# A change to a kernel

A Trainium2 kernel in raw Bass. Each change is traced through the code before it is run; then its result is given, and at the end why.

## The inputs

From the reference program:

~~~python
D_MODEL = 2048
BATCH = 1
SEQ = 512
DEPTH = 2
N_MIXERS = 2
N_A_LAYERS = (DEPTH + 1) // 2
N_B_LAYERS = DEPTH // 2
EPS = 1e-6
EXPAND = 2
CHUNK = 128
A_WIDTH = EXPAND * D_MODEL
A_GROUPS = 16
A_GROUP_DIM = A_WIDTH // A_GROUPS
B_HEAD_DIM = 128
B_HEADS = D_MODEL // B_HEAD_DIM
B_WIDTH = B_HEADS * B_HEAD_DIM
Q_BLOCK = 128
FORGET_BIAS_MEAN = 3.0
kernel_name = "hybrid_gmlp_fox_interleaved"
_drawn_inputs = setup_inputs
def setup_inputs(seed: int = 0) -> dict:
    key = jax.random.key(seed)
    ks = jax.random.split(key, 13)
    f32 = jnp.float32
    x = jax.random.normal(ks[0], (BATCH, SEQ, D_MODEL), f32)
    a_norm_g = 1.0 + 0.05 * jax.random.normal(ks[1], (N_A_LAYERS, D_MODEL), f32)
    a_w_in = jax.random.normal(ks[2], (N_A_LAYERS, D_MODEL, 3 * A_WIDTH), f32) * D_MODEL ** -0.5
    a_v_norm_g = 1.0 + 0.05 * jax.random.normal(ks[3], (N_A_LAYERS, A_WIDTH), f32)
    a_w_s = jax.random.normal(ks[4], (N_A_LAYERS, A_GROUPS, CHUNK, CHUNK), f32) * CHUNK ** -0.5
    a_b_s = 1.0 + 0.1 * jax.random.normal(ks[5], (N_A_LAYERS, A_GROUPS, CHUNK), f32)
    a_w_out = jax.random.normal(ks[6], (N_A_LAYERS, A_WIDTH, D_MODEL), f32) * A_WIDTH ** -0.5
    b_norm_g = 1.0 + 0.05 * jax.random.normal(ks[7], (N_B_LAYERS, D_MODEL), f32)
    b_w_in = jax.random.normal(ks[8], (N_B_LAYERS, D_MODEL, 4 * B_WIDTH + B_HEADS), f32) * D_MODEL ** -0.5
    b_f_bias = FORGET_BIAS_MEAN + 0.5 * jax.random.normal(ks[9], (N_B_LAYERS, B_HEADS), f32)
    b_q_norm_g = 1.0 + 0.05 * jax.random.normal(ks[10], (N_B_LAYERS, B_HEAD_DIM), f32)
    b_k_norm_g = 1.0 + 0.05 * jax.random.normal(ks[11], (N_B_LAYERS, B_HEAD_DIM), f32)
    b_w_out = jax.random.normal(ks[12], (N_B_LAYERS, B_WIDTH, D_MODEL), f32) * B_WIDTH ** -0.5
    return {"x": x, "a_norm_g": a_norm_g, "a_w_in": a_w_in, "a_v_norm_g": a_v_norm_g,
            "a_w_s": a_w_s, "a_b_s": a_b_s, "a_w_out": a_w_out,
            "b_norm_g": b_norm_g, "b_w_in": b_w_in, "b_f_bias": b_f_bias,
            "b_q_norm_g": b_q_norm_g, "b_k_norm_g": b_k_norm_g, "b_w_out": b_w_out}
def setup_inputs(seed=0):
    import zlib
    import numpy as np
    out = dict(_drawn_inputs(seed))
    spreads = {}
    factors = {'a_v_norm_g': 4.413, 'b_norm_g': 3.763, 'b_q_norm_g': 7.548, 'b_k_norm_g': 8.0}
    for name, (base, spread) in spreads.items():
        noise = np.random.default_rng([zlib.crc32(name.encode()), seed]).standard_normal(out[name].shape)
        drawn = base * np.exp(spread * noise) if base else spread * noise
        out[name] = __import__('jax').numpy.asarray(drawn.astype(out[name].dtype))
    for name, factor in factors.items():
        out[name] = (out[name] * factor).astype(out[name].dtype)
    return out
~~~

## The kernel

This version passes the check below. Parts that the changes do not touch are left out, as marked.

~~~python
from contextlib import ExitStack
import concourse.bass as bass
from concourse import mybir
F32 = mybir.dt.float32
F32R = mybir.dt.float32r
BF16 = mybir.dt.bfloat16
ACT = mybir.ActivationFunctionType
ALU = mybir.AluOpType
AX = mybir.AxisListType
ds = bass.ds
P = 128
EPS = 1e-6
def build_trunk(nc, x, a_norm_g, a_w_in, a_v_norm_g, a_w_s, a_b_s, a_w_out,
                b_norm_g, b_w_in, b_f_bias, b_q_norm_g, b_k_norm_g, b_w_out, out):
    SEQ, D = x.shape[1], x.shape[2]
    NT = SEQ // P
# ... lines 17 to 22 left out
    FB = 512
    HF = SEQ // 2
    NF = D // FB
    KP = KC // 2
    KY = AW // P
    VU = AW // (2 * FB)
    ZU = AW // FB
    NU = VU + ZU
# ... lines 31 to 35 left out
    STEPS = NU * 2 * KP
    B0 = NF * KY
    UB = NU
    KIND = ["qk", "vz", "qk", "vz", "qk", "vz", "vz", "qk"]
# ... lines 40 to 42 left out
    NB_U = len(KIND)
    NUT = UB + NB_U
    HG = 4
# ... lines 46 to 66 left out
    with ExitStack() as ctx:
        base = (nc.sbuf_base + 31) // 32 * 32
        def at(name, offset, shape, dt=F32):
            return nc.alloc_sbuf_tensor_at(name, shape, dt, offset=base + offset)
# ... lines 71 to 78 left out
        raw = at("raw", 114688, [P, 4, 4, FB])
# ... lines 80 to 83 left out
        eU = at("eU", 188416, [P, 2, FB])
        cA = at("cA", 192512, [P, 2, FB])
        zs = at("zs", 180224, [P, 2, 6, HF])
        stage = at("stage", 192512, [P, 3, NT, 2 * P])
        y0 = at("y0", 196608, [P, NT, FB])
        vg_row = at("vg_row", 196608, [P, 2, FB])
        junk_v = at("junk_v", 200704, [P, FB])
        ws_raw = at("ws_raw", 202752, [P, 4, P])
        t2 = at("t2", 204800, [P, 2, FB])
        yhl = at("yhl", 0, [P, KY - 4, 2, SEQ], F32R)
        ytail = at("ytail", 180224, [P, 4, 2, SEQ], F32R)
        w_raw = at("w_raw", 114688, [P, R, FB])
        w_hi = at("w_hi", 147456, [P, R, FB], F32R)
        w_lo = at("w_lo", 163840, [P, R, FB], F32R)
        acc = [at(f"acc{f}", (122880, 131072, 139264, 196608)[f], [P, NT, FB]) for f in range(NF)]
        junk_b = at("junk_b", 192512, [P, 2, FB])
# ... lines 100 to 105 stand in the diff
        f_rows = at("f_rows", 196608, [P, 4, SEQ])
        wf_0, wf_1 = (wf_raw[:, :].rearrange("p (k e h) -> p k e h", e=2, h=H)[:, :, e:e + 1, :] for e in range(2))
        wf_parts = [(wf_0, 1.0), (wf_1, 1.0), (wf_0, -1.0), (wf_sum[:, :, :, :], 1.0)]
        rstd_row, f_lin, f_min, f_abs = (f_rows[0:H, i, :] for i in range(4))
        f_log, f_one, cum_T = rstd_row, f_lin, f_abs
        qkT = at("qkT", 0, [P, HG, 2, SEQ])
        qkT_12 = at("qkT_12", 147456, [P, 2, 2, SEQ])
        qkT_14 = at("qkT_14", 163840, [P, 2, 2, SEQ])
        vz = at("vz", 16384, [P, 2, 2, NT, 2 * HD])
        NBK = NT * (NT + 1) // 2
        probs = at("probs", 32768, [P, 2, NBK * P])
        probs_T = at("probs_T", 43008, [P, 2, NBK * P])
        y_s = at("y_s", 53248, [P, 3, 2, SEQ], F32R)
        y_s3 = at("y_s3", 122880, [P, 2, SEQ], F32R)
        accb = [at(f"accb{f}", (65536, 90112, 74752, 99328)[f], [P, NT, FB]) for f in range(NF)]
        cum_row = at("cum_row", 196608, [P, 2, SEQ])
# ... lines 122 to 152 left out
        hrstd = small("hrstd", [P, NT])
# ... lines 154 to 167 left out
        ps = [ctx.enter_context(nc.psum_tensor(f"ps{i}", [P, 4, 512], F32)) for i in range(2)]
        pP, pX, pY, pR = ps[0][:, 0:2, :], ps[0][:, 2:4, :], ps[1][:, 0:2, :], ps[1][:, 2:4, :]
        pR_c = pR.rearrange("p b (c d) -> p (b c) d", d=GD)
        raw_loaded = [sem(f"raw_loaded{s}") for s in range(4)]
        rawb_loaded = [sem(f"rawb_loaded{s}") for s in range(3)]
# ... lines 173 to 176 left out
        lo1_ready = sem("lo1_ready")
# ... lines 178 to 244 left out
        lo_ready = sem("lo_ready")
# ... lines 246 to 259 left out
        qkT_psum = sem("qkT_psum")
        qkT_out = sem("qkT_out")
        qkT_stored = [sem("qkT_stored0"), sem("qkT_stored1")]
        v_b = sem("v_b")
        tanh_b = sem("tanh_b")
        z_b = sem("z_b")
# ... lines 266 to 290 left out
        lastT_ready = sem("lastT_ready")
        attended = sem("attended")
        yb_ready = sem("yb_ready")
        yT_psum = sem("yT_psum")
        yh_ready = sem("yh_ready")
        yl_ready = sem("yl_ready")
        tile2_used = sem("tile2_used")
        half_done = sem("half_done")
        half_added = sem("half_added")
        out_stored = sem("out_stored")
        block = ctx.enter_context(nc.Block())
        def step_of(u, ph, k):
            return (u * 2 + ph) * KP + k
        def first(u):
            return u == 0 or u == UB
        def halves_before(u):
# ... lines 307 to 318 stand in the diff
            own = u >= UB and KIND[u - UB] == "vz"
            return [(e1v if own else e1, c11_ready, 0, 1), (cA, c21_ready, 2, 1),
                    (eU, c12_ready, 0, 0), (e57v if own else e57, c22_ready, 2, 0)]
        buffers = products_of(0)
        def turns_before(u):
            return 4 * sum(KIND[b] == "vz" and KIND[b - 1] == "qk" for b in range(1, u - UB))
        def stores_before(u):
            return 4 * sum(KIND[b - 1] == "vz" for b in range(1, u - UB))
        def bank_of(h):
            if h % 2 or h == 0:
                pair, n = pR, (h + 1) // 2
            else:
                pair, n = pY, h // 2 - 1
            return pair[:, n % 2, :], pair[:, 1 - n % 2, :]
        def before(h):
            return h - 2 if h >= 3 else h - 1 if h == 1 else None
# ... lines 335 to 344 left out
        def _(sp):
            def load_x(n):
                c = n % KP
                if 3 <= n:
                    sp.wait_ge(x_turned, min(n - 2, KP))
                if n >= KP:
                    sp.wait_ge(sq_ready, (n - KP + 1) * NT)
                sp.dma_start(stage[:, n % 3, :, :], x_t[:, :, c * 2 * P:(c + 1) * 2 * P]).then_inc(x_loaded[n % 3], 16)
            def weights(u, row):
                if u < VU:
                    return a_v[row:row + P, u, :, :]
                if u < NU:
                    return a_uz[row:row + P, :, (u - VU) * FB:(u - VU + 1) * FB]
                g0, g1 = HALVES[u - UB]
                c = (0 if KIND[u - UB] == "qk" else 2 * D) + g0 * FB
                apart = D + (g1 - g0) * FB
                o = max(0, c + 2 * apart - 4 * D)
                return b_w_in[0][row:row + P, c - o:c - o + 2 * apart].rearrange("r (s c) -> r s c", s=2)[:, :, o:o + FB]
            def load_step(u, ph, k):
# ... lines 364 to 370 stand in the diff
                    sp.wait_ge(x_turned, KP + 2 * f + 2)
                    sp.wait_ge(sqb_ready, NT * (f + 1))
                elif g >= 4:
                    sp.wait_ge(lo1_ready, g - 3)
                k1, k2 = weights(u, 2 * k * P), weights(u, (2 * k + 1) * P)
                if ph == 0:
                    sp.dma_start(slot[:, 1:3, :], k1).then_inc(loaded, 16)
                    if first(u):
                        sp.dma_start(slot[:, 0, :], k2[:, 0, :]).then_inc(loaded, 16)
                    else:
                        sp.dma_start(slot[:, 0:4:3, :], k2).then_inc(loaded, 16)
                else:
                    q = u * KP + k
                    sp.dma_start(slot[:, 0:4:3, :], k2).then_inc(loaded, 16)
                    sp.wait_ge(t2_stored[q % 2], (q // 2 + 1) * 16)
                    sp.dma_start(slot[:, 2, :], t2_dram[k, :, :]).then_inc(loaded, 16)
            def load_y(k):
                if k < 2:
                    sp.wait_ge(t2_stored[k], VU * KP * 8 + ZU * KP * 8)
                    if k == 0:
                        for s in range(2):
                            sp.wait_ge(yA_stored[s], (ZU - 2) * 16)
                else:
                    sp.wait_ge(yAl_ready, k - 1)
                if k == KY - 8:
                    for s in range(2):
                        sp.wait_ge(yA_stored[s], (ZU - 1) * 16)
                sp.dma_start(t2[:, k % 2, :], yT_dram[k, :, :]).then_inc(y_loaded[k % 2], 16)
            def load(i):
                f, k = i // KY, K_ORDER[i // KY][i % KY]
                if i >= R:
                    sp.wait_ge(lo_ready, i - R + 1)
                sp.dma_start(w_raw[:, i % R, :], a_out[k * P:(k + 1) * P, f * FB:(f + 1) * FB])\
                    .then_inc(w_loaded[i % R], 16)
            def load2(i):
                p, f, k = i // (2 * NF), i // 2 % NF, i % 2
                row = (2 * p + k) * HD
                if i >= R:
                    sp.wait_ge(lo_ready, B0 + i - R + 1)
                sp.dma_start(w2_raw[:, i % R, :], b_out[row:row + HD, f * FB:(f + 1) * FB])\
                    .then_inc(w_loaded[i % R], 16)
            def load_acc(f):
                sp.wait_ge(step_done, step_of(NUT - 1, 1, f // 2 * 3 + 3))
                sp.dma_start(accb[f][:, :, :], x2_dram[f, :, :, :]).then_inc(accb_loaded[f], 16)
# ... lines 415 to 433 left out
            sp.wait_ge(lo1_ready, STEPS - 3)
# ... lines 435 to 437 left out
            for i in range(R, B0):
                f, k = i // KY, i % KY
                load(i)
                if f == 0 and k + 3 < KY - 4:
                    load_y(k + 3)
                if f == 0 and 12 <= k < 24:
                    if k == 12:
                        sp.wait_ge(lo1_ready, STEPS)
                    t, c = (k - 12) % NT, (k - 12) // NT
                    sp.dma_start(acc[c][:, t, :], x_t[:, t, c * FB:(c + 1) * FB]).then_inc(acc_loaded, 16)
                elif f == 1 and k < NT:
                    if k == 0:
                        sp.wait_ge(yA_psum, 2 * ZU)
                    sp.dma_start(acc[3][:, k, :], x_t[:, k, 3 * FB:4 * FB]).then_inc(acc3_loaded, 16)
                elif f == NF - 1 and k in (24, 26, 28):
                    load_step(UB, 0, (k - 24) // 2)
            for u in range(UB, NUT):
                for ph in range(2):
                    for k in range(KP):
                        if step_of(u, ph, k) >= STEPS + 3:
                            load_step(u, ph, k)
            sp.wait_ge(lo1_ready, STEPS + NB_U * 2 * KP - 2)
            for i in range(R):
                load2(i)
            load_acc(0)
            load_acc(1)
            for i in range(R, 2 * NF * NP):
                load2(i)
                if i == R or i == R + 2:
                    load_acc(2 + (i - R) // 2)
            for f in range(NF):
                for th in range(2):
                    sp.wait_ge(half_added, (NP - 1) * 2 * NF + 2 * f + th + 1)
                    sp.dma_start(out_t[:, 2 * th:2 * th + 2, f * FB:(f + 1) * FB],
                                 accb[f][:, 2 * th:2 * th + 2, :]).then_inc(out_stored, 16)
            sp.wait_ge(out_stored, 16 * 2 * NF)
        @block.gpsimd
        def _(pool):
            pool.memset(ident[:, :], 0.0).then_inc(const_ready, 1)
            pool.memset(ident_b[:, :], 0.0).then_inc(const_ready, 1)
            pool.memset(mask_b[:, :], 0.0).then_inc(const_ready, 1)
# ... lines 479 to 489 left out
            for i in range(VU):
# ... lines 491 to 501 left out
                for b, (buf, done, t0, n1) in enumerate(buffers):
                    g0 = i * 4 + n1 * 2
                    pool.wait_ge(v_gained, 4 * i + b + 1)
                    for t in range(2):
                        pool.dma_start(v_dram[g0:g0 + 2, :, t0 + t, :].rearrange("g p d -> p g d"),
                                       buf[:, t, :].rearrange("p (g d) -> p g d", g=2)).then_inc(v_stored, 16)
# ... lines 508 to 520 left out
            for j in range(ZU):
# ... lines 522 to 525 left out
                for e, buf in enumerate((cA, eU)):
                    pool.dma_start(buf[:, :, :].rearrange("p s (c d) -> p (s c d)", d=GD),
                                   v_dram[2 * j + e, :, :, :].rearrange("p c d -> p (c d)")).then_inc(v_loaded[e], 16)
                if j < ZU - 1:
                    for e, buf in enumerate((cA, y0[:, 0:2, :])):
                        pool.wait_ge(yA_out, 2 * j + e + 1)
                        pool.dma_start(yT_dram[4 * j + 2 * e:4 * j + 2 * e + 2, :, :].rearrange("k p t -> p k t"),
                                       buf if e else buf[:, :, :]).then_inc(yA_stored[e], 16)
# ... lines 534 to 563 left out
            def first_loads(i):
                if i == 0:
                    for s in range(2):
                        pool.wait_ge(qkT_stored[s], 16 * (H - HG))
# ... lines 568 to 572 left out
                elif i == 6:
                    pool.wait_ge(cum_stored, 16)
                    pool.wait_ge(own_stored, 16 * stores_before(NUT))
                    load_cum(0)
                    load_cum(1)
            def store_products(u):
                if u == NUT - 2:
                    pool.wait_ge(vz_stored, 16 * stores_before(u + 1))
                    pool.wait_ge(own_stored, 16 * stores_before(u + 1))
                (gv, gz), n = HALVES[u - UB], stores_before(u + 1) // 2
                z0, z1, v0, v1 = products_of(u)
                pieces = [(v0, 0, v_b, 1), (v1, 0, v_b, 2), (v1, 1, v_b, 2), (z0, 0, z_b, 1), (z0, 1, z_b, 2),
                          (v0, 1, v_b, 2), (z1, 0, z_b, 2), (z1, 1, z_b, 2)]
                for i, ((buf, _, t0, _), t, ready, count) in enumerate(pieces):
                    pool.wait_ge(ready, n + count)
                    if u + 2 < NUT:
                        pool.wait_ge(step_done, step_of(u + 1, 0, 0) + i + 2)
                    else:
# ... lines 591 to 596 stand in the diff
                    if u == NUT - 2:
                        first_loads(i)
            for u in range(UB + 1, NUT):
                b = u - UB
                if KIND[b - 1] == "vz":
                    store_products(u - 1)
                elif KIND[b] == "vz":
                    qk_power(turns_before(u) // 4)
                    for r in range(HG):
                        h = turns_before(u) + r
                        pool.wait_ge(qkT_out, h + 1)
                        for n, g in enumerate(HALVES[b - 1]):
                            pool.dma_start(qkT_dram[HG * g + r, :, n, :], stg[:, r % 2, n, :])\
                                .then_inc(qkT_stored[r % 2], 16)
                if b == 2:
                    pool.wait_ge(cumT_ready, 1)
                    pool.dma_start(cum_dram, cum_T).then_inc(cum_stored, 16)
            pool.wait_ge(step_done, step_of(NUT - 1, 1, 2))
            load_qkT(2)
            pool.wait_ge(step_done, step_of(NUT - 1, 1, 3))
            load_qkT(3)
            pool.wait_ge(step_done, step_of(NUT - 1, 1, 4))
            load_vz(1)
            pool.wait_ge(vz_stored, 16 * stores_before(NUT))
# ... lines 621 to 633 left out
        def _(act):
# ... lines 635 to 639 left out
            def high(u, ph, k):
                g, n = step_of(u, ph, k), width_of(u, ph)
                act.wait_ge(t_ready, g + 1)
                if g == STEPS:
                    act.wait_ge(step_done, STEPS)
                elif g == STEPS + 1:
                    act.wait_ge(tile_used, B0)
# ... lines 647 to 657 left out
            def x_leave(k):
# ... lines 659 to 662 left out
                if k == KP:
                    act.wait_ge(tile_used, B0 - KY + 4)
                c, gain = k % KP, a_gain if k < KP else b_gain
                turned = pX if KP <= k < 2 * KP - 2 else pR
                for e in range(2):
                    ins = act.activation(zs[:, k % 2, 2 + e:5 + e:2, :],
                                         turned[:, e, :].rearrange("p (h t) -> p h t", h=2),
                                         ACT.Copy, scale=gain[:, 2 * c + e:2 * c + e + 1])
                ins.then_inc(z_ready, 1)
            def x_high1(k):
                c = k % KP
                act.wait_ge(z_ready, k + 1)
                if k >= KP:
                    act.wait_ge(tile_used, B0 - KY + 10 + 2 * c + 1)
# ... lines 677 to 680 left out
            def x_high2(k):
# ... lines 682 to 684 left out
                if k >= KP:
                    act.wait_ge(tile_used, B0)
# ... lines 687 to 693 left out
                    act.wait_ge(x1_ready, KP)
                    act.wait_ge(s4_ready, KP)
                else:
                    act.wait_ge(sq_ready, i * NT)
                for t in range(NT):
                    act.activation(junk_x[:, t, :], stage[:, n % 3, t, :], ACT.Square,
                                   accum_out=ssx8[:, t, c:c + 1]).then_inc(sq_ready, 1)
            def middle_leave(u):
                (p1, *_), _, _, (p57, *_) = products_of(u)
                act.wait_ge(m1_done, u + 1)
                if first(u):
                    act.wait_ge(x1_ready, KP if u == 0 else 2 * KP)
                    act.wait_ge(s4_ready, KP if u == 0 else 2 * KP)
                elif u <= VU:
                    act.wait_ge(v_stored, u * 128)
                elif u < NU:
# ... lines 710 to 715 stand in the diff
                    act.wait_ge(own_stored, 16 * stores_before(u + 1))
                    act.wait_ge(cum_stored, 16)
                act.activation(p1[:, :, :], pP, ACT.Copy).then_inc(e1_ready, 1)
                act.wait_ge(m7_done, u + 1)
                act.activation(p57[:, :, :], pX, ACT.Copy).then_inc(e7_ready, 1)
            def end_leave(u):
                act.wait_ge(m6_done, u + 1)
                if u == 0:
                    act.wait_ge(sq_ready, KP * NT)
                if u > UB:
                    act.wait_ge(qkT_psum, turns_before(u + 1))
                    if stores_before(u + 1):
                        act.wait_ge(vz_stored, 16 * stores_before(u + 1))
                act.activation(eU[:, :, :], pP, ACT.Copy).then_inc(eU_ready, 1)
            def v_gate(i, b):
                buf, done, t0, n1 = buffers[b]
# ... lines 732 to 734 left out
                for t in range(2):
                    act.activation(buf[:, t, :], buf[:, t, :], ACT.Gelu_apprx_tanh,
                                   scale=rstd_a[:, t0 + t:t0 + t + 1]).then_inc(v_gelu, 1)
                for t in range(2):
# ... lines 739 to 741 left out
                    act.activation(junk_v[:, :], buf[:, t, :], ACT.Square,
                                   accum_out=vsq[:, t0 + t, 2 * i + n1:2 * i + n1 + 1]).then_inc(vsq_ready, 1)
            def z_gate(j, h):
                z, z_done, t0, _ = buffers[h]
# ... lines 746 to 754 left out
                for t in range(2):
                    ins = act.activation(y0[:, t0 + t, :], z[:, t, :], ACT.Tanh, scale=hrstd_a[:, t0 + t:t0 + t + 1])
                ins.then_inc(tanh_ready, 1)
                act.wait_ge(m_done, VU + j + 1)
                for t in range(2):
                    ins = act.activation(m[:, t, :], m[:, t, :], ACT.Gelu_apprx_tanh,
                                         scale=rstd_a[:, t0 + t:t0 + t + 1])
                ins.then_inc(gelu_ready, 1)
            def v_scale(j, e):
                buf = (cA, eU)[e]
# ... lines 765 to 767 left out
                m = buf[:, :, :].rearrange("p s (c d) -> p (s c) d", d=GD)
                for c in range(NT):
                    ins = act.activation(m[:, c, :], m[:, c, :], ACT.Copy, scale=vrstd[:, c:c + 1])
                ins.then_inc(v_scaled, 1)
# ... lines 772 to 774 left out
            def y_high(k):
                act.wait_ge(y_loaded[k % 2], (k // 2 + 1) * 16)
                if k == 0:
                    act.wait_ge(step_done, STEPS - KP)
                elif k == KC:
                    act.wait_ge(step_done, STEPS)
# ... lines 781 to 843 left out
            def x_square_b(f, t):
# ... lines 845 to 849 left out
                if n == 0:
                    act.wait_ge(tile_used, B0 - KY + 4)
# ... lines 852 to 855 left out
            act.wait_ge(step_done, STEPS - 1)
# ... lines 857 to 860 left out
            for f in range(NF):
                for k in range(KY):
                    if f * KY + k + LEAD < B0:
# ... lines 864 to 895 left out
                elif k < 7:
                    x_square_b(NF - 1, k - 3)
            middle_leave(UB)
            x_high2(KP + 1)
            x_high2(KP + 2)
            for k in range(1, KP):
                high(UB, 1, k)
                if k + 2 < KP:
                    x_high2(KP + k + 2)
            def qk_square(n, u, i):
                buf, done, t0, _ = products_of(u)[i]
                c = 4 * n + QK_ORDER.index(i)
                act.wait_ge(done, u + 1)
                if c == 0:
                    act.wait_ge(rstd_ready, 1)
                if c >= 2:
# ... lines 912 to 919 stand in the diff
                for t in range(2):
                    ins = act.activation(stg[:, c % 2, t, :], buf[:, t, :], ACT.Square,
                                         scale=rstd[:, t0 + t, :])
                ins.then_inc(qk_squares, 1)
            def qk_turned(h):
                act.wait_ge(qkT_psum, h + 1)
                if h % HG < 2:
                    act.wait_ge(qkss_ready, h // HG * 4 + 4)
                if h >= 2:
                    act.wait_ge(qkT_stored[h % 2], 32 * (h // 2))
                if h == 0:
                    act.wait_ge(gain_ready, 1)
                act.activation(stg[:, h % 2, 0, :], pR[:, 0, :], ACT.Copy)
                act.activation(stg[:, h % 2, 1, :], pR[:, 1, :], ACT.Copy, scale=gk_col).then_inc(qkT_out, 1)
            def v_scale_b(u, i):
                buf, done, t0, _ = products_of(u)[2 + i]
                act.wait_ge(done, u + 1)
                for t in range(2):
                    ins = act.activation(buf[:, t, :], buf[:, t, :], ACT.Copy, scale=rstd[:, t0 + t, :])
                ins.then_inc(v_b, 1)
            def z_tanh(u, i):
                buf, done, t0, _ = products_of(u)[i]
                n = stores_before(u + 1) // 4
                act.wait_ge(done, u + 1)
# ... lines 944 to 954 stand in the diff
                    act.wait_ge(consts_loaded, 112)
                elif n == 3:
                    act.wait_ge(wf_sum_low, 1)
                w, sign = wf_parts[n]
                act.activation(wf_hl[:, n, :, 0:2 * H].rearrange("p k (d h) -> p k d h", d=2),
                               w.broadcast_to([P, KP, 2, H]), ACT.Copy, scale=sign).then_inc(wf_hi_ready, 1)
            def forget_exp():
                act.wait_ge(f_step, 4)
                act.activation(f_abs, f_lin, ACT.Abs, bias=fb_col[0:H, :]).then_inc(f_act, 1)
                act.wait_ge(f_act, 1)
                act.activation(f_abs, f_abs, ACT.Exp, scale=-1.0).then_inc(f_act, 1)
            def forget_log():
                act.wait_ge(f_act, 2)
                act.activation(f_abs, f_abs, ACT.Ln, bias=1.0).then_inc(f_act, 1)
            def exps(h):
                s = side_of(h)
                for n, i in enumerate(Q_ROWS[0:3]):
                    p = probs[:, s, row_at[i]:row_at[i] + (i + 1) * P]
                    act.wait_ge(logits, 3 * h + n + 1)
                    act.activation(p, p, ACT.Exp, scale=-1.0, bias=nmin[:, s, i:i + 1],
                                   accum_out=rsum[:, s, i:i + 1]).then_inc(probs_ready, 1)
            def last_exp(h):
# ... lines 977 to 979 left out
                act.activation(p, p, ACT.Exp, scale=-1.0, bias=nmin[:, s, 1:2],
                               accum_out=rsum[:, s, 1:2]).then_inc(last_probs, 1)
            def probs_turned(h):
                one, two = bank_of(h)
                act.wait_ge(probsT_psum, h + 1)
                for b, bank in enumerate((one, two)):
                    ins = act.activation(probs_T[:, side_of(h), b * 4 * P:(b + 1) * 4 * P], bank, ACT.Copy)
                ins.then_inc(probsT_ready, 1)
# ... lines 988 to 998 left out
            for u in range(UB + 1, NUT):
                b = u - UB
                turns = KIND[b] == "vz" and KIND[b - 1] == "qk"
                for ph in range(2):
                    for k in range(KP):
                        high(u, ph, k)
                        if ph == 0:
                            store_t2(u, k)
                            if k == 0:
                                end_leave(u - 1)
                                if u - 1 > UB and KIND[b - 2] == "qk" and KIND[b - 1] == "vz":
                                    qk_turned(turns_before(u) - 1)
# ... lines 1011 to 1018 left out
                            elif k <= 4:
                                if b == 3 and k == 1:
                                    forget_log()
                                qk_square(turns_before(u) // 4, u - 1, QK_ORDER[k - 1])
                        else:
                            if k == 0:
                                middle_leave(u)
                            if turns and 5 <= k:
                                qk_turned(turns_before(u) + k - 5)
# ... lines 1028 to 1031 left out
                            if u == NUT - 1:
# ... lines 1033 to 1047 left out
            def split2(i):
                act.wait_ge(w_loaded[i % R], (B0 + i) // R * 16 + 16)
                if i >= R:
                    act.wait_ge(tile2_used, i - R + 1)
                elif i == 0:
                    act.wait_ge(step_done, step_of(NUT - 1, 1, KP - 1))
                act.activation(w2_hi[:, i % R, :], w2_raw[:, i % R, :], ACT.Copy).then_inc(hi_ready, 1)
            def own_turned(r):
                h = H - HG + r
                act.wait_ge(qkT_psum, h + 1)
                act.activation(qkT_of(h)[:, 0, :], pX[:, 0, :], ACT.Copy)
                act.activation(qkT_of(h)[:, 1, :], pX[:, 1, :], ACT.Copy, scale=gk_col).then_inc(qkT_out, 1)
# ... lines 1060 to 1062 left out
            end_leave(NUT - 1)
            split2(2)
            split2(3)
            for p in range(1, NP + 1):
                e, o, m = 2 * p, 2 * p + 1, 2 * NF * (p - 1)
                for i in range(2 * NF):
# ... lines 1069 to 1078 left out
                    if p == 1 and 2 <= i < 6:
                        qk_square(NP // 2 - 1, NUT - 1, QK_ORDER[i - 2])
# ... lines 1081 to 1094 left out
        def _(pe):
# ... lines 1096 to 1107 left out
            def wait_pR(u):
# ... lines 1109 to 1114 left out
                elif u > UB and turns_before(u) > turns_before(u - 1):
                    pe.wait_ge(qkT_out, turns_before(u))
                else:
                    pe.wait_ge(c11_ready, u)
            def first_half(u, k):
                g, one, end = step_of(u, 0, k), k == 0, k == KP - 1
                pe.wait_ge(lo1_ready, g + 1)
# ... lines 1122 to 1155 left out
            def second_half(u, k):
                last = u == NUT - 1
                g, one, end = step_of(u, 1, k), k == 0, k == KP - 1
                pe.wait_ge(lo1_ready, g + 1)
# ... lines 1160 to 1248 left out
            def tile(i, S, hi, lo, start, stop):
                s = i % R
                pe.wait_ge(lo_ready, i + 1)
# ... lines 1252 to 1296 left out
            def turn_head(h, u, dst):
# ... lines 1298 to 1303 left out
                mm.then_inc(qkT_psum, 1)
# ... lines 1305 to 1329 left out
            def score(h):
# ... lines 1331 to 1335 left out
                if h == 0:
                    pe.wait_ge(c11_ready, NUT)
                elif h == 2:
                    pe.wait_ge(c12_ready, NUT)
# ... lines 1340 to 1417 left out
            for u in range(UB + 1, NUT):
# ... lines 1419 to 1421 left out
                for k in range(KP):
                    second_half(u, k)
                    if KIND[b] == "vz" and KIND[b - 1] == "qk" and 3 <= k < 7:
                        h = turns_before(u) + k - 3
# ... lines 1426 to 1436 left out
            def half_block(p, f, th):
                m = (p * NF + f) * 2 + th
                if m == 0:
                    pe.wait_ge(eU_ready, NUT)
                elif m == 1:
                    pe.wait_ge(c21_ready, NUT)
# ... lines 1443 to 1447 left out
                for k in range(2):
                    n = (p * NF + f) * 2 + k
                    pe.wait_ge(lo_ready, B0 + n + 1)
# ... lines 1451 to 1483 left out
            for p in range(1, NP + 1):
                for i in range(2 * NF):
                    if p < NP:
                        heads(p, i - (p == 1))
                    if i == 0 and 3 <= p < 7:
# ... lines 1489 to 1491 left out
                        turn_head(h, NUT - 1, pX)
                    half_block(p - 1, i // 2, i % 2)
        @block.vector
        def _(dve):
            def sums(u, ph, k):
                g = step_of(u, ph, k)
                m = raw_of(g)
                dve.wait_ge(*raw_wait(g))
                if ph == 0:
                    dve.tensor_tensor(m[:, 0:2, :], m[:, 0:2, :], m[:, 1:3, :], ALU.add).then_inc(t_ready, 1)
                else:
                    dve.tensor_tensor(m[:, 1, :], m[:, 3, :], m[:, 2, :], ALU.add).then_inc(t_ready, 1)
            def sum_t2(u, k):
                g, q = step_of(u, 0, k), u * KP + k
# ... lines 1506 to 1508 left out
                dve.tensor_tensor(t2[:, q % 2, :], raw_of(g)[:, 0, :], raw_of(g)[:, 2, :], ALU.add)\
                    .then_inc(t2_ready, 1)
            def low_halves(u):
                g = step_of(u, 0, 0)
                for i, (done, count) in enumerate(((hi1_half, halves_before(u) + 1), (hi1_ready, g + 1))):
                    r = slice(2 * i, 2 * i + 2)
                    dve.wait_ge(done, count)
                    ins = dve.tensor_tensor(u_lo[:, u_of(g), r, :], raw_of(g)[:, r, :],
                                            u_hi[:, u_of(g), r, :].bitcast(F32), ALU.subtract)
                ins.then_inc(lo1_ready, 1)
            def low(u, ph, k):
                g, n = step_of(u, ph, k), width_of(u, ph)
                dve.wait_ge(hi1_ready, g + 1)
                dve.tensor_tensor(u_lo[:, u_of(g), 0:n, :], raw_of(g)[:, 0:n, :],
                                  u_hi[:, u_of(g), 0:n, :].bitcast(F32), ALU.subtract).then_inc(lo1_ready, 1)
            def x_sums(k):
# ... lines 1525 to 1529 left out
                dve.scalar_tensor_tensor(z2[:, c, 0, :], z[:, 0, :], -1.0, z[:, 5, :], ALU.mult, ALU.subtract)\
                    .then_inc(s2_ready, 1)
                dve.wait_ge(s2_ready, k + 1)
                dve.scalar_tensor_tensor(z2[:, c, 1, :], z[:, 3, :], -1.0, z2[:, c, 0, :], ALU.mult, ALU.subtract)\
                    .then_inc(s4_ready, 1)
                dve.wait_ge(x1h_ready, k + 1)
                if k >= KP:
                    dve.wait_ge(tile_used, B0 - KY + 12 + 2 * min(c, KP - 3))
# ... lines 1538 to 1546 left out
            def x_stats_a():
                dve.wait_ge(sq_ready, KP * NT)
                dve.tensor_reduce(msx_a[:, 0, :], ssx8[:, :, :], AX.X, ALU.add).then_inc(means_ready, 1)
                dve.wait_ge(means_ready, 1)
                dve.tensor_scalar(msx_a[:, 1, :], msx_a[:, 0, :], 1.0 / D, EPS, ALU.mult, ALU.add)\
                    .then_inc(means_ready, 1)
                dve.wait_ge(rstda_ready, 1)
                dve.tensor_scalar(hrstd_a[:, :], rstd_a[:, :], 0.5, None, ALU.mult).then_inc(hrstda_ready, 1)
            def sum_57(u):
                e = products_of(u)[3][0]
                dve.wait_ge(e7_ready, u + 1)
                if first(u):
                    dve.wait_ge(step_done, step_of(u, 1, 0))
                else:
                    dve.wait_ge(m5_done, u if u < UB else u - 1)
                dve.tensor_tensor(e[:, :, :], e[:, :, :], pY, ALU.add).then_inc(e57_ready, 1)
            def sum_11(u):
                e = products_of(u)[0][0]
                dve.wait_ge(e1_ready, u + 1)
                dve.wait_ge(step_done, step_of(u + 1, 0, 0) if first(u) else step_of(u, 1, 0))
                dve.tensor_tensor(e[:, :, :], e[:, :, :], pR, ALU.add).then_inc(c11_ready, 1)
            def sums_end(u):
# ... lines 1569 to 1577 left out
                dve.tensor_tensor(cA[:, :, :], eU[:, :, :], pX, ALU.add).then_inc(c21_ready, 1)
                dve.wait_ge(e57_ready, u + 1)
                dve.scalar_tensor_tensor(e[:, :, :], e[:, :, :], -1.0, eU[:, :, :], ALU.mult, ALU.subtract)\
# ... lines 1581 to 1583 left out
                else:
                    dve.wait_ge(step_done, step_of(u + 1, 0, 0))
                dve.scalar_tensor_tensor(eU[:, :, :], eU[:, :, :], -1.0, pY, ALU.mult, ALU.subtract)\
                    .then_inc(c12_ready, 1)
            def v_gain(i, b):
                buf, _, t0, n1 = buffers[b]
                dve.wait_ge(vg_loaded, i * 16 + 16)
                dve.wait_ge(vsq_ready, (4 * i + b + 1) * 2)
                dve.tensor_tensor(buf[:, :, :], buf[:, :, :], vg_row[:, n1:n1 + 1, :].broadcast_to([P, 2, FB]), ALU.mult)\
                    .then_inc(v_gained, 1)
            def v_stats():
                dve.tensor_reduce(vms[:, 0, :], vsq[:, :, :], AX.X, ALU.add).then_inc(means_ready, 1)
                dve.wait_ge(means_ready, 3)
                dve.tensor_scalar(vms[:, 1, :], vms[:, 0, :], 1.0 / AW, EPS, ALU.mult, ALU.add).then_inc(means_ready, 1)
            def z_silu(j, h):
                t0 = 2 * h
                dve.wait_ge(tanh_ready, 2 * j + h + 1)
                dve.scalar_tensor_tensor(y0[:, t0:t0 + 2, :], y0[:, t0:t0 + 2, :], 1.0, buffers[h][0][:, :, :],
                                         ALU.add, ALU.mult).then_inc(silu_ready, 1)
            def z_times_u(j, h):
                t0 = 2 * h
                dve.wait_ge(silu_ready, 2 * j + h + 1)
                dve.wait_ge(gelu_ready, 2 * j + h + 1)
                for t in range(2):
                    ins = dve.scalar_tensor_tensor(y0[:, t0 + t, :], y0[:, t0 + t, :], hrstd_a[:, t0 + t:t0 + t + 1],
                                                   buffers[2 + h][0][:, t, :], ALU.mult, ALU.mult)
                if h == 1:
                    ins.then_inc(y0_ready, 1)
            def mix_leave(j, e):
# ... lines 1613 to 1617 left out
                dve.scalar_tensor_tensor(m, pR_c, bs_col[:, g:g + 1], m, ALU.add, ALU.mult).then_inc(y_ready, 1)
# ... lines 1619 to 1696 left out
            def split(i):
                dve.wait_ge(hi_ready, i + 1)
                dve.tensor_tensor(w_lo[:, i % R, :], w_raw[:, i % R, :], w_hi[:, i % R, :].bitcast(F32),
                                  ALU.subtract).then_inc(lo_ready, 1)
            def add_out(f):
# ... lines 1702 to 1706 left out
                for b in range(2):
                    o = acc[f][:, 2 * b:2 * b + 2, :]
                    ins = dve.tensor_tensor(o, ps[f % 2][:, 2 * b:2 * b + 2, :], o, ALU.add)
                    if f == NF - 1:
                        ins.then_inc(sum3_out, 1)
                if f < NF - 1:
                    ins.then_inc(sum_out, 1)
            def x_means():
                dve.wait_ge(sqb_ready, NF * NT)
                dve.tensor_reduce(msx[:, 0, :], ssx[:, :, :], AX.X, ALU.add).then_inc(means_ready, 1)
                dve.wait_ge(means_ready, 5)
                dve.tensor_scalar(msx[:, 1, :], msx[:, 0, :], 1.0 / D, EPS, ALU.mult, ALU.add).then_inc(means_ready, 1)
                dve.wait_ge(consts_loaded, 96)
                dve.scalar_tensor_tensor(gk_col, qg_col, -SCALE, kg_col, ALU.mult, ALU.mult).then_inc(gain_ready, 1)
            dve.wait_ge(step_done, STEPS - 1)
# ... lines 1722 to 1724 left out
            for f in range(NF):
                for k in range(KY):
                    if f * KY + k + LEAD < B0:
# ... lines 1728 to 1767 left out
            for k in range(KP):
# ... lines 1769 to 1780 left out
                elif k == 6:
                    dve.wait_ge(rstd_ready, 1)
                    dve.tensor_scalar(hrstd[:, :], rstd[:, :, 0], 0.5, None, ALU.mult).then_inc(hrstd_ready, 1)
            sum_t2(UB + 1, 0)
            def qk_sum(n, u, i):
                c = 4 * n + QK_ORDER.index(i)
                dve.wait_ge(qk_squares, c + 1)
                dve.tensor_reduce(qkss[:, i, :, :],
                                  stg[:, c % 2, :, :].rearrange("p t (h d) -> p t h d", d=HD), AX.X, ALU.add)\
                    .then_inc(qkss_ready, 1)
            def qk_mean(n, i):
                dve.wait_ge(qkss_ready, 4 * n + QK_ORDER.index(i) + 1)
                dve.tensor_scalar(qkms[:, i, :], qkss[:, i, :, :].rearrange("p t h -> p (t h)"), 1.0 / HD, EPS,
                                  ALU.mult, ALU.add).then_inc(qkms_ready, 1)
            def qk_norm(n, u, i):
                buf, _, t0, _ = products_of(u)[i]
                c = 4 * n + QK_ORDER.index(i) + 1
                dve.wait_ge(qkr_ready, c)
                r = qkr[:, i, :, :, 0]
                dve.tensor_tensor(r, r, rstd[:, t0:t0 + 2, :].broadcast_to([P, 2, HG]), ALU.mult).then_inc(qkr_scaled, 1)
                dve.wait_ge(qkr_scaled, c)
                m = buf[:, :, :].rearrange("p t (h d) -> p (t h) d", d=HD)
                for t in range(2):
                    ins = dve.tensor_tensor(m[:, t * HG:(t + 1) * HG, :], m[:, t * HG:(t + 1) * HG, :],
                                            qkr[:, i, t, :, :].broadcast_to([P, HG, HD]), ALU.mult)
                ins.then_inc(qk_normed, 1)
            def z_half(u, i):
# ... lines 1808 to 1814 stand in the diff
                dve.tensor_tensor(wf_sum[:, :, :, :], wf_0, wf_1, ALU.add).then_inc(wf_sum_low, 1)
            def wf_low(n):
                w, sign = wf_parts[n]
                dve.wait_ge(wf_hi_ready, n + 1)
                if n == 3:
                    dve.wait_ge(wf_sum_low, 1)
                dve.scalar_tensor_tensor(wf_hl[:, n, :, 2 * H:3 * H], w[:, :, 0, :], sign,
                                         wf_hl[:, n, :, 0:H].bitcast(F32), ALU.mult, ALU.subtract).then_inc(wf_sum_low, 1)
            def forget_rows():
                dve.wait_ge(own_stored, 64)
                dve.wait_ge(rstdT_psum, 1)
                dve.tensor_copy(rstd_row, pR[0:H, 1, :]).then_inc(f_step, 1)
            def forget_leave():
                dve.wait_ge(f_psum, 1)
                dve.wait_ge(f_step, 1)
                dve.tensor_copy(f_abs, pR[2 * H:3 * H, 0, :]).then_inc(f_step, 1)
                dve.wait_ge(f_step, 2)
                dve.tensor_tensor(f_lin, pR[0:H, 0, :], f_abs, ALU.add).then_inc(f_step, 1)
                dve.wait_ge(f_step, 3)
                dve.tensor_tensor(f_lin, f_lin, rstd_row, ALU.mult).then_inc(f_step, 1)
                dve.wait_ge(f_step, 4)
                dve.tensor_scalar(f_min, f_lin, fb_col[0:H, :], 0.0, ALU.add, ALU.min).then_inc(f_step, 1)
            def forget_sums():
# ... lines 1838 to 1842 left out
                dve.tensor_tensor_scan(cum_T, f_one, f_log, 0.0, ALU.mult, ALU.add).then_inc(cumT_ready, 1)
            def row_logits(h):
# ... lines 1845 to 1847 left out
                for n, i, bank, c in ((1, 3, one, 0), (2, 2, two, 0), (2, 0, two, 3 * P)):
                    w = (i + 1) * P
                    dve.wait_ge(scores, 2 * h + n)
                    dve.tensor_tensor_reduce(out=probs[:, s, row_at[i]:row_at[i] + w], in0=bank[:, c:c + w],
                                             in1=cum_row[:, h % 2, 0:w], scale=1.0, scalar=3e38, op0=ALU.add,
                                             op1=ALU.min, accum_out=nmin[:, s, i:i + 1]).then_inc(logits, 1)
            def last_row_logits(h):
# ... lines 1855 to 1857 left out
                dve.tensor_tensor_reduce(out=probs[:, s, row_at[1]:row_at[1] + 2 * P], in0=one[:, 0:2 * P],
                                         in1=cum_row[:, h % 2, 0:2 * P], scale=1.0, scalar=3e38, op0=ALU.add,
                                         op1=ALU.min, accum_out=nmin[:, s, 1:2]).then_inc(last_logits, 1)
            def row_scales(h):
# ... lines 1862 to 1866 left out
                dve.tensor_tensor(rinv[:, s, :], rinv[:, s, :], hrstd[:, :], ALU.mult).then_inc(rinv_ready, 1)
            def gate_head(h):
# ... lines 1869 to 1874 left out
                for t in range(NT):
                    ins = dve.scalar_tensor_tensor(yb[:, e, t, :], two[:, t * P:(t + 1) * P], rinv[:, s, t:t + 1],
                                                   vz[:, p % 2, 1, t, e * HD:(e + 1) * HD], ALU.mult, ALU.mult)
                ins.then_inc(yb_ready, 1)
# ... lines 1879 to 1883 left out
            for u in range(UB + 1, NUT):
                b = u - UB
                n = turns_before(u) // HG
# ... lines 1887 to 1913 left out
                for k in range(KP):
                    if k + 1 < KP:
                        sums(u, 1, k + 1)
                    elif u + 1 < NUT:
                        sums(u + 1, 0, 0)
                    if u == NUT - 1:
# ... lines 1920 to 1926 left out
                    if k == KP - 1 and u + 1 < NUT:
# ... lines 1928 to 1932 left out
                    elif k == 1 and u < NUT - 1:
# ... lines 1934 to 1944 left out
                    elif u == NUT - 1:
# ... lines 1946 to 1958 left out
            def split2(i):
                dve.wait_ge(hi_ready, B0 + i + 1)
                dve.tensor_tensor(w2_lo[:, i % R, :], w2_raw[:, i % R, :], w2_hi[:, i % R, :].bitcast(F32),
                                  ALU.subtract).then_inc(lo_ready, 1)
            def add_half(m):
# ... lines 1964 to 1971 left out
                dve.tensor_tensor(o, (pP, pX)[th], o, ALU.add).then_inc(half_added, 1)
# ... lines 1973 to 1975 left out
            sums_end(NUT - 1)
            split2(2)
            split2(3)
            for p in range(1, NP + 1):
                e, o, m = 2 * p, 2 * p + 1, 2 * NF * (p - 1)
                for i in range(2 * NF):
# ... lines 1982 to 1991 left out
                    if p == 1:
                        if 3 <= i < 7:
                            qk_sum(NP // 2 - 1, NUT - 1, QK_ORDER[i - 3])
                            qk_mean(NP // 2 - 1, QK_ORDER[i - 3])
                    elif p == 2:
                        if i in (2, 3, 6, 7):
                            qk_norm(NP // 2 - 1, NUT - 1, QK_ORDER[(i - 2) % 4 if i < 4 else i - 4])
# ... lines 1999 to 2029 left out
~~~

## The check

Each version is built for the chip and then run in the instruction-level simulator with its race detector on. The run must end, and the outputs must be finite and agree with the reference within bounds. A version can fail by a data race, a semaphore race, a deadlock, NaN or inf, wrong values, a read of memory that it has not written, or a refusal by the build. The simulator fills memory that was never written with NaN and refuses most reads of bytes that still belong to an earlier tile.

## Change 1, to the kernel above

~~~diff
--- before.py
+++ after.py
@@ -100,6 +100,7 @@
         e1v = at("e1v", 196608, [P, 2, FB])
         e57v = at("e57v", 200704, [P, 2, FB])
         stg = at("stg", 114688, [P, 2, 2, FB])
+        z_t = at("z_t", 180224, [P, 2, 2, FB])
         wf_raw = at("wf_raw", 114688, [P, KC * H])
         wf_sum = at("wf_sum", 115712, [P, KP, 1, H])
         wf_hl = at("wf_hl", 116224, [P, 4, KP, 3 * H], F32R)
@@ -307,12 +308,31 @@
             return u - 1 if u <= UB else u - 2
         def width_of(u, ph):
             return 4 if first(u) == (ph == 1) else 3
+        slot_of, use_of, user_of = {}, {}, {}
+        last_use, uses = {}, [0] * 4
+        for g in range(NUT * 2 * KP):
+            if g < STEPS:
+                pick = g % 4
+            elif g < STEPS + 3:
+                pick = g - STEPS + 1
+            else:
+                fourth = g < step_of(UB + 1, 0, 0) or step_of(UB + 4, 0, 4) <= g < step_of(UB + 5, 0, 0) or \
+                    g >= step_of(UB + 6, 0, 4)
+                pick = min(range(0 if fourth else 1, 4),
+                           key=lambda n: last_use[n] if n or last_use[0] >= STEPS else STEPS - 1)
+            slot_of[g], user_of[g] = pick, last_use.get(pick)
+            last_use[pick] = g
+            uses[pick] += 1
+            use_of[g] = uses[pick]
         def raw_of(g):
-            return raw[:, g % 4, :, :] if g < STEPS else raw[:, 1 + (g - STEPS) % 3, :, :]
+            return raw[:, slot_of[g], :, :]
         def raw_wait(g):
-            if g < STEPS:
-                return raw_loaded[g % 4], (g // 4 + 1) * 32
-            return rawb_loaded[(g - STEPS) % 3], ((g - STEPS) // 3 + 1) * 32
+            n = slot_of[g]
+            if g < STEPS or n == 0:
+                return raw_loaded[n], use_of[g] * 32
+            return rawb_loaded[n - 1], (use_of[g] - STEPS // 4) * 32
+        def fourth_done(u):
+            return max(g for g in slot_of if slot_of[g] == 0 and g < step_of(u, 0, 0)) + 1
         def u_of(g):
             return g % 2 if g < STEPS else (g + 1) % 2
         def products_of(u):
@@ -364,7 +384,13 @@
                 g = step_of(u, ph, k)
                 slot, loaded = raw_of(g), raw_wait(g)[0]
                 if g >= STEPS + 3:
-                    sp.wait_ge(lo1_ready, g - 2)
+                    if slot_of[g] == 0 and user_of[g] < STEPS:
+                        sp.wait_ge(lo_ready, B0)
+                    else:
+                        sp.wait_ge(lo1_ready, user_of[g] + 1)
+                    if slot_of[g] == 0 and turns_before(u):
+                        for n in range(2):
+                            sp.wait_ge(qkT_stored[n], 32 * (turns_before(u) // 2))
                 elif g >= STEPS:
                     f = g - STEPS
                     sp.wait_ge(x2_stored[f], 16)
@@ -591,6 +617,8 @@
                         pool.wait_ge(step_done, step_of(u + 1, 0, min(i + 2, KP - 1)))
                     if u == UB + 1 and i == 4:
                         pool.wait_ge(consts_loaded, 96)
+                        for r in range(2):
+                            pool.wait_ge(qkT_stored[r], 32 * (turns_before(u + 1) // 2))
                         pool.dma_start(wf_raw[:, :], wf_dram).then_inc(consts_loaded, 16)
                     pool.dma_start(vz_dram[int(ready is z_b), gz if ready is z_b else gv, :, t0 + t, :], buf[:, t, :])\
                         .then_inc(own_stored if 0 < i < 5 else vz_stored, 16)
@@ -710,6 +738,7 @@
                     act.wait_ge(y0_ready, u - VU)
                 elif KIND[u - UB] == "qk":
                     act.wait_ge(qkT_psum, turns_before(u))
+                    act.wait_ge(z_b, stores_before(u + 1) // 2)
                 elif u == UB + 1:
                     act.wait_ge(x2_stored[NF - 1], 16)
                 else:
@@ -912,8 +941,8 @@
                     act.wait_ge(qkss_ready, c - 1)
                 if c == 4:
                     act.wait_ge(f_psum, 1)
-                elif c > 4 and c % 4 < 2:
-                    act.wait_ge(z_b, stores_before(u + 1) // 2)
+                elif n != 1 and c % 4 < 2:
+                    act.wait_ge(lo1_ready, fourth_done(u + 1))
                 for s in range(2):
                     if c and c % 4 < 2:
                         act.wait_ge(qkT_stored[s], 32 * 2 * n)
@@ -944,11 +973,11 @@
                 if u == UB + 1:
                     act.wait_ge(hrstd_ready, 1)
                 if i == 0:
-                    for s in range(2):
-                        act.wait_ge(qkT_stored[s], 32 * (turns_before(u + 1) // 2))
-                    act.wait_ge(z_b, 2 * n)
+                    act.wait_ge(qkT_psum, turns_before(u + 1))
+                    if n:
+                        act.wait_ge(z_b, 2 * n)
                 for t in range(2):
-                    ins = act.activation(stg[:, i, t, :], buf[:, t, :], ACT.Tanh, scale=hrstd[:, t0 + t:t0 + t + 1])
+                    ins = act.activation(z_t[:, i, t, :], buf[:, t, :], ACT.Tanh, scale=hrstd[:, t0 + t:t0 + t + 1])
                 ins.then_inc(tanh_b, 1)
             def wf_high(n):
                 if n == 0:
@@ -1808,7 +1837,7 @@
                 buf = products_of(u)[i][0]
                 n = stores_before(u + 1) // 2 + i
                 dve.wait_ge(tanh_b, n + 1)
-                dve.scalar_tensor_tensor(buf[:, :, :], stg[:, i, :, :], 1.0, buf[:, :, :], ALU.add, ALU.mult)\
+                dve.scalar_tensor_tensor(buf[:, :, :], z_t[:, i, :, :], 1.0, buf[:, :, :], ALU.add, ALU.mult)\
                     .then_inc(z_b, 1)
             def wf_add():
                 dve.wait_ge(consts_loaded, 112)
~~~

### Trace

1. Hunks, in order.
- H1 adds `z_t` at 180224, 8192 bytes.
- H2 replaces the round-robin of `raw` slots by `slot_of`, `use_of` and `user_of`, and adds `fourth_done`.
- H3 changes the waits in `load_step`.
- H4 adds `qkT_stored` waits before the `wf_raw` DMA.
- H5 adds a `z_b` wait in `middle_leave` for "qk" units.
- H6 changes the `stg` wait in `qk_square`.
- H7 moves the tanh output from `stg` to `z_t` and changes its waits.
- H8 makes `z_half` read `z_t`.

2. Constants: KP=8, VU=4, ZU=8, NU=UB=12, STEPS=192, NUT=20. Unit 12 has steps 192-207, unit 16 has 256-271, unit 18 has 288-303, and unit 19 has 304-319. A slot of `raw` is 4·512·4 = 8192 bytes: slot 0 at 114688, slot 1 at 122880, slot 2 at 131072, slot 3 at 139264, ending at 147456. `stg` is exactly slot 0. `wf_raw`, `wf_sum` and `wf_hl` (ending at 122368) lie inside it.

3. H2 by hand. After step 191 every slot has 48 uses. Steps 192, 193, 194 take slots 1, 2, 3. At 195 the key of slot 0 is 191, so slot 0 is picked, with user 188. Four-way rotation follows, with 199, 203 and 207 in slot 0. Steps 208-259 rotate over slots 1, 2, 3, and 259 lands in 1. Step 260 takes 0, then 261→2, 262→3, 263→1, with 264 and 268 in 0. Steps 272-291 rotate 2, 3, 1, and 291 lands in 3. Step 292 takes 0, then 293→1, 294→2, 295→3, and from there the slot is g%4. The tail is 316→0, 317→1, 318→2, 319→3.

4. Do the counts match? Step 195 is use 49 of slot 0, so `raw_loaded[0]` must reach 1568, and each step adds two DMAs of 16. Step 192 gives (49-48)·32 = 32 on `rawb_loaded[0]`. The counts agree, and each reload waits for `lo1_ready` of its own previous user, so two uses of one semaphore are not in flight together.

5. H3, load 195: slot 0 last held `w_raw`. `sp.wait_ge(lo_ready, B0)` covers every `split`, and each `split` waits `hi_ready`, so both readers are finished. Load 260 waits `lo1_ready` 208 and both `qkT_stored` at 32·(8/2) = 128. Two groups of four heads give 2·2·32 = 128 each. Load 292 waits for 192, and three groups give 192. The last head, h=11, leaves at unit 18, phase 0, k=0, before step 292 is needed, so no cycle appears there.

6. H6: squares c=0,1 wait `fourth_done(13)` = 208, which covers step 207 in slot 0. For n=1 slot 0 has no load between 207 and 260, and c=4 waits `f_psum`. For n=2 the wait is 269, covering step 268. For n=3 it is 317, covering step 316. `stg` is therefore guarded on each entry.

7. H4: at `u == UB + 1` the count is 32·(4/2) = 64 on each semaphore, the full total of heads 0-3. `wf_high(0)` waits `consts_loaded` 112, which follows that DMA. The dropped dependence on tanh data in `stg` is no longer needed, since none is there.

8. H1, H5, H7, H8: does `z_t` clash with live data? `zs` covers 180224-192512, and `middle_leave` makes the first `p1` write wait `x1_ready` and `s4_ready`, so `e1` probably shares these bytes. The allocation line of `e1` is left out. On that reading `z_tanh(13)` waits `qkT_psum` 4, all turns of unit 12's products. Unit 14 then waits `z_b` 2 before writing `p1`. Unit 19 waits `z_b` 16/2 = 8, and four "vz" units give 8. Second-round tanh waits `z_b` 2. These values fit. All `z_t` accesses are SBUF float32 of shape [P,512] or [P,2,512], legal for ScalarE and VectorE. The placement of the `z_half` calls is left out. The first z store is paced inside phase 0, which suggests they precede the middle leave.

9. The tail remains: which later users of the `raw` bytes rely on the old slot order without going through `raw_of`? One is `y_s3` at 122880, in slot 1, formerly of step 318 and now of 317, hence freed earlier. Another is `w2_raw`, whose allocation is left out. Its loads follow
`sp.wait_ge(lo1_ready, STEPS + NB_U * 2 * KP - 2)`, which is `lo1_ready` ≥ 318, i.e. steps through 317 have been read. For i<4 `load2` has no other wait.

10. Where can `w2_raw` be? The same pattern occurs earlier: `sp.wait_ge(lo1_ready, STEPS - 3)` is 189, exactly step 188, the last user of slot 0, where `w_raw` sits. By the old rule, step 317 is in slot 1+(125%3) = 3, step 318 in slot 1 and step 319 in slot 2. At count 318 only slot 3 had just become free. Slots 1 and 2 were still live, and slot 0 is needed by `stg` for the last squares. A wait on `lo1_ready` protects raw bytes, since the operand area below 114688 is protected by `step_done`, as in `load_acc`. The printed evidence puts `w2_raw` (8192 bytes) at 139264, slot 3.

11. Under the new map slot 3 belongs to step 319. Its load waits `lo1_ready` 316 (user 315) and is consumed by `sums(19,1,7)`, `high(19,1,7)` and `low(19,1,7)`, whose increment is number 320. SP issues `load2(0)` to `load2(3)` at 318. Nothing between 318 and 320 holds them back: the ACT wait on `step_done` in `split2(0)` guards the reading of `w2_raw` and the writing of `w2_hi`, not the DMA write.

12. Could the queue order save it? Both DMAs come from SP, but the Trainium skill's DMA page says that a later DMA is not ordered behind an earlier one on the same queue, and a DMA's order against ScalarE and VectorE reads needs a semaphore. Thus the b_out tiles can overwrite step 319's weights while their high and low parts are being formed. The old map had step 317 there, which the count 318 did close.

13. Weighing: waits for `stg`, `wf` and `z_t` hold on the printed lines. The unchanged tail wait matches the old owner of slot 3, while the new owner is two steps later. The gap in the case against the tail wait is the unprinted address of `w2_raw`. The forecast is a data race between the first `load2` DMAs and the accesses of step 319 to `raw` slot 3. Corrupted values would be its consequence.

Verdict before the run: it fails with a data race (chance of passing: 17 in 100).

### Result

The version failed with a data race.

~~~text
RaceCondition: Single-core race (core 0)
WRITE(w2_raw_101) without proper synchronization with prior op WRITE(raw_55) that updates rawb_loaded2 to 1200, but this WRITE only waited on rawb_loaded2 >= 1184. Both are SDMA packets (numbered per (queue, engine) ring, over the whole run, in the order their producers registered them): prior is packets on HWDGE queue of SP (qSPDynamicHW) engines 0,1,2,3,4,5,6,7,8,9,10,11,12,13,14,15 (#823 on engine 0); current is packets on HWDGE queue of SP (qSPDynamicHW) engines 0,1,2,3,4,5,6,7,8,9,10,11,12,13,14,15 (#825 on engine 0): same ring (engine 0), but no packet from #823 up to (not including) #82 [cut]
Prior Instruction I-1631 :  SP DMACopy wait:S[lo1_ready]>=316 out=[dt.float32@raw_55_set+6144:[[8192, 128], [1536, 2], [1, 512]]] in=[dt.float32@in_b_w_in_dram_set+15760896:[[8208, 128], [2048, 2], [1, 512]]] queue=qSPDynamicHW mode=Copy oob_is_err=True cce_op=AluOpType.bypass single_packet=False ant_dge_precooked=True  update:S[rawb_loaded2]+=16
Current Instruction I-1635 :  SP DMACopy wait:S[lo1_ready]>=318 out=[dt.float32@w2_raw_101_set:[[2048, 128], [1, 512]]] in=[dt.float32@in_b_w_out_dram_set:[[2048, 128], [1, 512]]] queue=qSPDynamicHW mode=Copy oob_is_err=True cce_op=AluOpType.bypass single_packet=False ant_dge_precooked=True  update:S[w_loaded0]+=16
~~~

## Trying a fix

Steps 10-11 found it. Element offset 6144 is slot 3; the prior write's 1200 is step 319's first DMA, and the current write's 1184 is all of step 315. `load2(0)` stopped at `lo1_ready` 318; the repair needs 320, covering step 319. The message is cut after the ring comparison.

~~~diff
--- before.py
+++ after.py
@@ -483,5 +483,5 @@
                         if step_of(u, ph, k) >= STEPS + 3:
                             load_step(u, ph, k)
-            sp.wait_ge(lo1_ready, STEPS + NB_U * 2 * KP - 2)
+            sp.wait_ge(lo1_ready, STEPS + NB_U * 2 * KP)
             for i in range(R):
                 load2(i)
~~~

Count 320 follows `low(19, 1, 7)`, hence both loads of step 319 and every ScalarE and VectorE access to its slot. All four first `load2` calls stand behind it. A cycle is unlikely: both `split2` helpers are defined after the loops that form step 319, and that step needs no w2 tile. The remaining risk is a later fault that the first one hid, perhaps around `stg` or `y_s3`, whose slots are however freed by steps 316 and 317. Chance of passing: 85 in 100.

The patched version passed the check.

The run confirms that 320 closes the reported race, and in the check only: the patched version was not run on a chip. The patch cures the fault. No smaller count covers step 319, since 319 ends with step 318. The first `load2` DMAs can no longer be issued while the operands of the last two steps are being formed. Change 1 stays whole, though no run tested its hunks alone, and the printed lines show no other place to mend.

## Why change 1 failed

Before the change, step 317 was the last user of slot 3, since 1 + (125 % 3) = 3, and `lo1_ready` 318 closed it. The deciding rule is in the Trainium skill's DMA page: one queue or engine does not order the completion of two DMAs; only the full completion semaphore does. A chip could be harmed too, because step 319's weights can be overwritten (not run).

The trace in hindsight. The forecast was right. Step 11 decided it. Recounted: in slot 3 step 319 follows step 315 and is the 38th use since step 192, so its two DMAs end at 38·32 = 1216.

Step 4 is false in "each reload waits for `lo1_ready` of its own previous user": the load of step 195 waits `lo_ready` 128, and steps 192-194 take another branch. Step 5 gives the true wait for 195.

Step 10 placed `w2_raw` at 139264 by inference from the old wait; the named pair supports it. Step 8 guessed that `e1` shares the bytes and where `z_half` is called; the pass of the patched version settles those doubts for the checker only.

To carry over. When a change alters which step owns a buffer slot, recompute every literal semaphore count that frees this memory for a later tensor under another name, including waits outside the changed loader. A DMA that reuses the bytes needs a wait that follows the new last owner's load and every read of it, because the queue orders the DMA's write neither after an earlier DMA's write nor after an engine's read.
